# A change to a kernel

A Trainium2 kernel in raw Bass. Each change is traced through the code before it is run; then its result is given, and at the end why.

## The inputs

From the reference program:

~~~python
D_MODEL = 1024
BATCH = 1
SEQ = 256
DEPTH = 1
CONV_WIDTH = 512
CONV_K = 3
N_HEADS = 8
HEAD_DIM = 64
V_DIM = 2 * HEAD_DIM
ATTN_QK = N_HEADS * 2 * HEAD_DIM
ATTN_V = N_HEADS * V_DIM
Q_BLOCK = 128
N_BUCKETS = 32
MAX_DISTANCE = 128
N_EXPERTS = 32
TOP_K = 4
D_EXPERT = D_MODEL
SWIGLU_ALPHA = 1.702
SWIGLU_LIMIT = 7.0
MOE_BLOCK = 256
D_IN = 3 * CONV_WIDTH + 2 * ATTN_QK + ATTN_V + 2 * D_MODEL
EPS = 1e-6
kernel_name = "hybrid_conv_diffattn_moe_adaln_block"
_drawn_inputs = setup_inputs
def setup_inputs(seed: int = 0) -> dict:
    key = jax.random.key(seed)
    ks = jax.random.split(key, 32)
    f32 = jnp.float32
    L = DEPTH
    def nrm(k, shape, scale):
        return jax.random.normal(k, shape, f32) * scale
    return {
        'x': nrm(ks[0], (BATCH, SEQ, D_MODEL), 1.0),
        'c': nrm(ks[1], (BATCH, D_MODEL), 1.0),
        'w_ada': nrm(ks[2], (L, D_MODEL, 6 * D_MODEL), 0.5 * D_MODEL ** -0.5),
        'b_ada': nrm(ks[3], (L, 6 * D_MODEL), 0.02),
        'norm1_g': 1.0 + nrm(ks[4], (L, D_MODEL), 0.02),
        'norm2_g': 1.0 + nrm(ks[5], (L, D_MODEL), 0.02),
        'w_in': nrm(ks[6], (L, D_MODEL, D_IN), D_MODEL ** -0.5),
        'conv_w': nrm(ks[7], (L, CONV_K, CONV_WIDTH), CONV_K ** -0.5),
        'conv_b': nrm(ks[8], (L, CONV_WIDTH), 0.02),
        'w_out_conv': nrm(ks[9], (L, CONV_WIDTH, D_MODEL), CONV_WIDTH ** -0.5),
        'lambda_q1': nrm(ks[10], (L, HEAD_DIM), 0.1),
        'lambda_k1': nrm(ks[11], (L, HEAD_DIM), 0.1),
        'lambda_q2': nrm(ks[12], (L, HEAD_DIM), 0.1),
        'lambda_k2': nrm(ks[13], (L, HEAD_DIM), 0.1),
        'subln_g': 1.0 + nrm(ks[14], (L, V_DIM), 0.02),
        'w_o_attn': nrm(ks[15], (L, ATTN_V, D_MODEL), ATTN_V ** -0.5),
        'w_merge': nrm(ks[16], (L, D_MODEL, D_MODEL), D_MODEL ** -0.5),
        'w_router': nrm(ks[17], (L, D_MODEL, N_EXPERTS), D_MODEL ** -0.5),
        'b_router': nrm(ks[18], (L, N_EXPERTS), 0.01),
        'w_gate_up': nrm(ks[19], (L, N_EXPERTS, D_MODEL, 2 * D_EXPERT), D_MODEL ** -0.5),
        'b_gate_up': nrm(ks[20], (L, N_EXPERTS, 2 * D_EXPERT), 0.02),
        'w_down': nrm(ks[21], (L, N_EXPERTS, D_EXPERT, D_MODEL), D_EXPERT ** -0.5),
        'b_down': nrm(ks[22], (L, N_EXPERTS, D_MODEL), 0.02),
        'rel_bias_table': nrm(ks[23], (N_BUCKETS, N_HEADS), 0.5),
        'normf_g': 1.0 + nrm(ks[24], (D_MODEL,), 0.02),
    }
def setup_inputs(seed=0):
    import zlib
    import numpy as np
    out = dict(_drawn_inputs(seed))
    spreads = {}
    factors = {'norm1_g': 4.313,
     'norm2_g': 27.712,
     'conv_b': 57.152,
     'lambda_q1': 200.0,
     'lambda_q2': 200.0,
     'subln_g': 179.748,
     'b_router': 56.64,
     'b_gate_up': 64.0,
     'b_down': 200.0,
     'normf_g': 24.77,
     'lambda_k2': 6.813,
     'rel_bias_table': 7.046}
    for name, (base, spread) in spreads.items():
        noise = np.random.default_rng([zlib.crc32(name.encode()), seed]).standard_normal(out[name].shape)
        drawn = base * np.exp(spread * noise) if base else spread * noise
        out[name] = __import__('jax').numpy.asarray(drawn.astype(out[name].dtype))
    for name, factor in factors.items():
        out[name] = (out[name] * factor).astype(out[name].dtype)
    return out
~~~

## The kernel

This version passes the check below. Parts that the changes do not touch are left out, as marked.

~~~python
import math
from contextlib import ExitStack
import numpy as np
import concourse.bass as bass
from concourse import mybir
F32 = mybir.dt.float32
F32R = mybir.dt.float32r
I32 = mybir.dt.int32
ALU = mybir.AluOpType
ACT = mybir.ActivationFunctionType
AX = mybir.AxisListType.X
P = 128
D = 1024
S = 256
KD = D // P
# ... lines 16 to 23 left out
E = 32
TOPK = 4
F = 1024
CAP = 64
# ... lines 28 to 33 left out
SLOT = 2048
NSLOT = 6
UP_SLOTS = 4
TWICE = 4
ROUNDS = -(-S // CAP)
CATCH_UP = 8
LAST_PARTS = [(0, 0), (1, 0), (0, 1), (1, 1)]
# ... lines 41 to 47 stand in the diff
NSMALL = 1300
Q0, K0, V0, Q1, K1, V1, CB, CC, CU, GA0, GA1, GB0, GB1, OC0, OC1, WO0, WO1, MG0, MG1 = range(19)
PANEL_COL = {CB: 0, CC: 512, CU: 1024, Q0: 1536, Q1: 2048, K0: 2560, K1: 3072, V0: 3584, V1: 4096,
             GA0: 4608, GA1: 5120, GB0: 5632, GB1: 6144}
CHUNKS = [(p, j) for j in range(2) for p in (Q0, K0, V0)]
CHUNKS += [(p, j) for p in range(Q1, 19) for j in range(1 if p in (OC0, OC1) else 2)]
CHUNK_NO = {pj: n for n, pj in enumerate(CHUNKS)}
LAST_CHUNK = {p: CHUNK_NO[(p, 0 if p in (OC0, OC1) else 1)] for p in range(19)}
ADA_FROM = 3
STREAM = [("w", n) for n in range(ADA_FROM)]
_ada = [("ada", b, k) for b in (1, 2) for k in range(KD)]
# ... lines 59 to 62 left out
STAGE, WIDE, WIDE_UNTIL = 3, 5, 16
# ... lines 64 to 75 left out
STAGE_ORDER = sorted(range(STAGE), key=lambda b: _last[b])
STAGE_LAST = [STREAM[_last[b]][1] for b in STAGE_ORDER]
AFTER = {7: [("att", 0)], 8: [("att", 1)], 9: [("att", 2)], 10: [("att", 3)], 11: [("att", 4)], 12: [("att", 5)],
         13: [("att", 6)], 14: [("att", 7)], 15: [("att", 8)], 16: [("att", 9)], 17: [("att", 10)],
# ... lines 80 to 86 stand in the diff
    def value(self):
        return self.n if self.base is None else self.base + self.n
    def done(self, ins):
        self.n += 1
        return ins.then_inc(self.sem, 1)
    def wait(self):
        self.eng.wait_ge(self.sem, self.value())
def dap(ap, offset, dims):
    return bass.AP(tensor=ap.tensor, offset=ap.offset + offset, ap=dims)
def backward(ap, blocks):
    dims = [list(ap.ap[0])]
    if blocks > T:
        dims.append([T * P, blocks // T])
    return bass.AP(tensor=ap.tensor, offset=ap.offset + P - 1, ap=dims + [[P, T], [-1, P]])
def block_kernel(nc, x, c, w_ada, b_ada, norm1_g, norm2_g, w_in, conv_w, conv_b, w_out_conv,
                 lambda_q1, lambda_k1, lambda_q2, lambda_k2, subln_g, w_o_attn, w_merge,
                 w_router, b_router, w_gate_up, b_gate_up, w_down, b_down, rel_bias_table, normf_g,
                 consts, buckets, out):
    with ExitStack() as ctx:
        base = [(nc.sbuf_base + 31) // 32 * 32]
        def region(cols):
            cols = -(-cols // 8) * 8
            base[0] += 4 * cols
            return base[0] - 4 * cols
        def at(name, offset, cols, dt=F32):
            return nc.alloc_sbuf_tensor_at(name, [P, cols], dt, offset=offset)
        def sb(name, cols):
            return at(name, region(cols), cols)
        def sem(name):
            return ctx.enter_context(nc.semaphore(name))
        x_sb = sb("x_sb", T * D)[:, :].rearrange("p (t n) -> p t n", t=T)
        o_xn = region(2048)
# ... lines 119 to 121 left out
        o_q = region(2048)
        r_q = at("r_q", o_q, 2048)
        o_k = region(2048)
        r_k = at("r_k", o_k, 2048)
        r_v = sb("r_v", 2048)
        o_gb = region(2048)
        r_gb = at("r_gb", o_gb, 2048)
# ... lines 129 to 132 left out
        o_bias, o_conv, o_bp, o_gate = region(2048), region(2048), region(2048), region(4096)
        in_order = [region(SLOT) for _ in range(STAGE)]
        o_stage = [in_order[STAGE_ORDER.index(b)] for b in range(STAGE)]
        o_oh, o_ol = region(2048), region(2048)
        o_w = [region(SLOT) for _ in range(4)]
        o_hh, o_hl = region(2048), region(2048)
        assert base[0] <= nc.sbuf_usable_end
        r_bias = at("r_bias", o_bias, 2048)
        r_gate = at("r_gate", o_gate, 4096)
        r_conv = at("r_conv", o_conv, 2048)
        stage = [at(f"stage{n}", o, SLOT) for n, o in enumerate([*o_stage, o_gate, o_gate + 8192])]
        w_hi = [at(f"w_hi{n}", o_w[2 * n], SLOT, F32R)[:, :].rearrange("p (k n) -> p k n", k=4) for n in range(2)]
        w_lo = [at(f"w_lo{n}", o_w[2 * n + 1], SLOT, F32R)[:, :].rearrange("p (k n) -> p k n", k=4) for n in range(2)]
        x_hi = at("x_hi", o_hh, 2048, F32R)[:, :].rearrange("p (k n) -> p k n", k=KD)
        x_lo = at("x_lo", o_hl, 2048, F32R)[:, :].rearrange("p (k n) -> p k n", k=KD)
        o_hi = at("o_hi", o_oh, 2048, F32R)[:, :].rearrange("p (k n) -> p k n", k=KD)
        o_lo = at("o_lo", o_ol, 2048, F32R)[:, :].rearrange("p (k n) -> p k n", k=KD)
        b_parts = at("b_parts", o_bp, 2048, F32R)
        b_hi = b_parts[:, 0:1024].rearrange("p (k n) -> p k n", k=KC)
        b_lo = b_parts[:, 1024:2048].rearrange("p (k n) -> p k n", k=KC)
# ... lines 153 to 160 stand in the diff
        mT = r_q[:, :].rearrange("p (k n) -> p k n", k=KD)
        h_sb = r_q[:, :].rearrange("p (k n) -> p k n", k=KD)
        kT = r_k[:, :].rearrange("p (k n) -> p k n", k=H)
        x1T = r_v[:, :].rearrange("p (k n) -> p k n", k=KD)
# ... lines 165 to 167 left out
        ga = r_gate[:, 0:2048].rearrange("p (k n) -> p k n", k=KD)
        gb = r_gate[:, 2048:4096].rearrange("p (k n) -> p k n", k=KD)
        bada = r_bada[:, :].rearrange("p (b n) -> p b n", b=4)
        mod_q = [r_work[:, 512 * q:512 * q + 512] for q in range(2)]
        mod = [*mod_q, *(bada[:, b, :] for b in range(1, 4))]
# ... lines 173 to 179 left out
        cs32 = r_cu[:, 1288:1544].rearrange("p (k n) -> p k n", k=KD)
# ... lines 181 to 192 left out
        g_rows = r_cu[:, 512:1024]
# ... lines 194 to 199 left out
        ident = cst[:, C_ID:C_ID + 128]
        tri = cst[:, C_TRI:C_TRI + 128]
        ones = cst[:, C_ONE:C_ONE + 128]
# ... lines 203 to 214 left out
        a1 = piece(KD)
        a2 = piece(KD)
        wr = piece(KD * E).rearrange("p (k n) -> p k n", k=KD)
        g2n = piece(KD)
        wra = piece(KD * E).rearrange("p (k n) -> p k n", k=KD)
# ... lines 220 to 238 left out
        ntop = piece(T)
        wsum = piece(T)
        cntm = piece(1)
        over = piece(4)
# ... lines 243 to 249 stand in the diff
        stage_landed = [sem(f"stage{n}_landed") for n in range(WIDE)]
        slot_landed = [sem(f"slot{n}_landed") for n in range(NSLOT + TWICE)]
        ada_used, up_used, down_used = sem("ada_used"), sem("up_used"), sem("down_used")
        x_landed, rows_landed, ada_b_landed = sem("x_landed"), sem("rows_landed"), sem("ada_b_landed")
# ... lines 254 to 256 left out
        wr_landed, late_landed, nf_landed = sem("wr_landed"), sem("late_landed"), sem("nf_landed")
# ... lines 258 to 280 left out
        logits_done, lg_ready, ex_ready, mask_ready, pos_done, comb_ready, routed = (
            sem("logits_done"), sem("lg_ready"), sem("ex_ready"), sem("mask_ready"), sem("pos_done"),
            sem("comb_ready"), sem("routed"))
# ... lines 284 to 297 left out
        def slot(j, parity):
            return NSLOT + j if j < TWICE and parity else j
        def wait_slot(eng, j, m, parity):
            eng.wait_ge(slot_landed[slot(j, parity)], 16 * m + 16 if j < TWICE else 16 * (2 * m + parity) + 16)
# ... lines 302 to 307 left out
        def wait_front_used(eng, what):
            if what[0] == "ada":
                eng.wait_ge(ada_used, KD * what[1] + what[2] + 1)
# ... lines 311 to 321 left out
        def front_source(what, half=0):
            if what[0] == "ada":
                _, b, k = what
                return w_ada[0, P * k:P * k + P, SLOT * b:SLOT * b + SLOT]
            p, j = CHUNKS[what[1]]
            if what[1] < 2:
                first = win[:, 2 * what[1] + half, PANEL_COL[Q0]:PANEL_COL[Q0] + 512]
                return dap(first, 0, [list(first.ap[0]), [PANEL_COL[K0] - PANEL_COL[Q0], 2], [1, 512]])
# ... lines 330 to 334 left out
            return w[:, 4 * j:4 * j + 4, col:col + 512]
        block = ctx.enter_context(nc.Block())
        @block.sync
        def _(sp):
# ... lines 339 to 349 stand in the diff
            def ada_quarter(q):
                for c in range(2):
                    n = 2 * q + c
                    for j in range(4):
                        row = P * (4 * c + j)
                        src = w_ada[0, row:row + P, 0:SLOT].rearrange("p (g q n) -> p g q n", g=2, q=4)[:, :, q, :]
                        dst = ada_first[n][:, 512 * j:512 * j + 512].rearrange("p (g n) -> p g n", g=2)
                        sp.dma_start(dst, src).then_inc(first_landed[n], 16)
                    if n == 0:
                        sp.wait_ge(bada_cleared, 2)
                        for qq in range(2):
                            sp.dma_start(mod_q[qq][0:1, :].rearrange("p (g n) -> p g n", g=2),
                                         dap(b_ada, 256 * qq, [[0, 1], [1024, 2], [1, 256]])).then_inc(ada_b_landed, 16)
                    if n == 1:
                        for i, v in enumerate((lambda_q1, lambda_k1, lambda_q2, lambda_k2)):
                            sp.dma_start(lam_rows[:, i, :], v).then_inc(lam_landed, 16)
            def ada_half():
                for c in range(4):
                    n = 4 + c
                    if n >= 5:
                        sp.wait_ge(ada_used, n - 4)
                    for j in range(2):
                        row = P * (2 * c + j)
                        src = w_ada[0, row:row + P, 0:SLOT].rearrange("p (g h n) -> p g h n", g=2, h=2)[:, :, 1, :]
                        dst = ada_first[n][:, 1024 * j:1024 * j + 1024].rearrange("p (g n) -> p g n", g=2)
                        sp.dma_start(dst, src).then_inc(first_landed[n], 16)
                    if n == 4:
                        for g in range(2):
                            sp.dma_start(bada[32 * g:32 * g + 1, 1, :],
                                         dap(b_ada, 1024 * g + 512, [[0, 1], [1, 512]])).then_inc(ada_h_landed, 16)
            ada_quarter(0)
            for n, what in enumerate(STREAM):
                if what == ("w", 1):
                    ada_quarter(1)
                    sp.dma_start(table, rel_bias_table).then_inc(bias_in, 16)
                    sp.dma_start(hot, buckets).then_inc(bias_in, 16)
# ... lines 386 to 388 left out
                if BEFORE[n] is not None:
                    wait_front_used(sp, STREAM[BEFORE[n]])
                if what[0] == "ada":
                    dst = buf[:, :]
                elif what[1] < 2:
                    dst = buf[:, 1024:2048].rearrange("p (q n) -> p q n", q=2)
                    sp.dma_start(buf[:, 0:1024].rearrange("p (q n) -> p q n", q=2),
                                 front_source(what)).then_inc(landed, 16)
                else:
# ... lines 398 to 432 stand in the diff
                        sp.wait_ge(up_used, UP_SLOTS * i + (j + 1))
                    else:
                        sp.wait_ge(down_used, 2 * i + (j - UP_SLOTS + 1))
# ... lines 436 to 458 stand in the diff
                sp.wait_ge(y_out, n + 1)
                sp.dma_start(out_dram[t, :, cols], x_sb[:, t, cols]).then_inc(stored, 16)
            sp.wait_ge(stored, 16 * 2 * T)
        @block.gpsimd
        def _(pool):
            own = Steps(pool, pool_step)
            def root(dst, src, n, t=0):
                w = slice(t, t + src.shape[1])
                own.done(nc.gpsimd.tensor_scalar(padded[:, w], src, 1.0 / n, EPS, ALU.mult, ALU.add))
                own.wait()
                return nc.gpsimd.tensor_tensor(dst, padded[:, w], minus_half[:, w], ALU.pow)
            def root_of_halves(t):
                own.done(nc.gpsimd.tensor_tensor(stat[:, 4 + t:5 + t], stat[:, 4 + t:5 + t], stat[:, 6 + t:7 + t],
                                                 ALU.add))
                own.wait()
# ... lines 474 to 476 left out
            own.done(nc.gpsimd.memset(minus_half, -0.5))
# ... lines 478 to 499 left out
        def _(pe):
            pe.wait_ge(rows_landed, 16 * 6)
            pe.transpose(ps[:, 7, 0:NVEC], rows, ident[0:NVEC, 0:NVEC]).then_inc(vec_turned, 1)
# ... lines 503 to 513 left out
            def lam_column():
                pe.wait_ge(lam_out, 1)
                pe.matmul(ps[:, 7, 16:17], ones[0:1, :], lam_s[:, 4:5], start=True, stop=True).then_inc(lam_ready, 1)
            def ada_chunk(b, k):
# ... lines 518 to 521 left out
                for g in range(4):
                    m = pe.matmul(ps[32 * g:32 * g + 32, 6, :], cs32[:, k, :], buf[:, 512 * g:512 * g + 512],
                                  start=(k == 0), stop=(k == KD - 1))
                m.then_inc(ada_used, 1)
            def ada_quarter_chunk(q, c):
                if c == 0 and q == 0:
                    pe.wait_ge(c_ready, 1)
                elif c == 0:
# ... lines 530 to 538 left out
                pe.wait_ge(first_landed[4 + c], 32)
                for r in range(4):
                    m = pe.matmul(ps[32 * r:32 * r + 32, 6, :], cs32[:, 2 * c + r // 2, :],
                                  ada_first[4 + c][:, 512 * r:512 * r + 512], start=(c == 0), stop=(c == 3))
                m.then_inc(ada_used, 1)
# ... lines 544 to 550 stand in the diff
                        m = pe.matmul(ps[:, 7, 2 * j:2 * j + 2], row, pair_sum, start=True, stop=True)
                    else:
                        m = pe.transpose(ps[:, 7, j * P:j * P + P], pick, ident)
                m.then_inc(mod_turned, 1)
# ... lines 555 to 560 left out
            def product_pass(n, step):
# ... lines 562 to 567 left out
                elif step == 1:
# ... lines 569 to 588 left out
            def product(n):
# ... lines 590 to 605 left out
                for h in range(2):
# ... lines 607 to 626 left out
                    for group in groups:
                        for i, (out_ap, lhs, rhs) in enumerate(group):
                            first = group is groups[0] and j == 0 and i == 0
                            last = group is groups[-1] and ends and i == len(group) - 1
# ... lines 631 to 636 left out
            def attention(n):
                if n < H:
# ... lines 639 to 647 left out
                    for m in range(2):
                        q, k = qT[HD * m:HD * m + HD, n, :], kT[HD * m:HD * m + HD, n, :]
                        pe.matmul(ps[:, 2 + m, 0:P], q[:, 0:P], k[:, 0:P], start=True, stop=True)
                        mm = pe.matmul(ps[:, 2 + m, P:P + S], q[:, P:S], k, start=True, stop=True)
                    mm.then_inc(scores_done, 1)
                if 1 <= n <= H:
# ... lines 654 to 656 left out
                    for j in range(3):
                        mm = pe.transpose(ps[:, 4, j * P:j * P + P], attn[:, j * P:j * P + P], ident)
                    mm.then_inc(attn_turned, 1)
# ... lines 660 to 671 left out
                if 3 <= n <= H + 2:
# ... lines 673 to 676 left out
                    for t in range(T):
                        mm = pe.transpose(ps[:, 7, t * P:t * P + P], o_n[:, t, :], ident)
                    mm.then_inc(o_turned, 1)
            def mod_step(n):
# ... lines 681 to 692 left out
                for half in range(2):
                    r = 32 * (g + half)
                    mm = pe.matmul(ps[:, 6 + half, :], ones[r:r + 1, :], mod[b][r:r + 1, :], start=True, stop=True)
                mm.then_inc(gate_rows, 1)
            def turn_x1(half, t):
# ... lines 698 to 704 stand in the diff
                    pe.wait_ge(x1T_dve, 1)
                else:
                    pe.wait_ge(x1T_ready, 2 * half + t + 1)
                for k in range(4 * half, 4 * half + 4):
                    mm = pe.matmul(ps[:, 6 + t, 0:E], x1T[:, k, t * P:t * P + P], wra[:, k, :],
                                   start=(k == 0), stop=(k == KD - 1))
                if half:
                    mm.then_inc(logits_done, 1)
            for n in range(len(CHUNKS)):
# ... lines 714 to 730 left out
                elif n in (1, 3):
# ... lines 732 to 740 left out
                if n == ROUTER_BIAS:
                    pe.wait_ge(wra_ready, 1)
                    pe.wait_ge(gates_ready, 2)
                    pe.matmul(ps[:, 7, 0:E], ones, wsh, start=True, stop=True).then_inc(bias_r_done, 1)
# ... lines 745 to 758 left out
            def gate_up_bias(i):
                pe.wait_ge(gu_free, i + 1)
                pe.wait_ge(sel_ready, i + 1)
                for g in range(2):
                    for j in range(2):
                        rows_of = slice(64 * g + 32 * j, 64 * g + 32 * j + 32)
                        pe.matmul(ps[CAP * g:CAP * g + CAP, j, :], sel[rows_of], bgu[rows_of, :],
# ... lines 766 to 771 left out
            pe.matmul(ps[:, 2, E:2 * E], ones, mask[:, 0, :], start=True, stop=False)
            pe.matmul(ps[:, 2, E:2 * E], tri, mask[:, 1, :], start=False, stop=True).then_inc(pos_done, 1)
            pe.matmul(ps[:, 3, 0:E], ones, mask[:, 0, :], start=True, stop=False)
            pe.matmul(ps[:, 3, 0:E], ones, mask[:, 1, :], start=False, stop=True).then_inc(pos_done, 1)
            def gather():
                for t in range(T):
                    for half in range(2):
                        mm = pe.matmul(ps[CAP * half:CAP * half + CAP, 2, :], g_hot[:, t, :],
                                       x_sb[:, t, 512 * half:512 * half + 512], start=(t == 0), stop=(t == T - 1))
                mm.then_inc(gathered, 1)
# ... lines 782 to 788 stand in the diff
            gather()
            start_sum(1, 1)
            turn_gathered(0)
            pe.wait_ge(comb_ready, 2)
            pe.wait_ge(routed, 1)
            for t in range(T):
                mm = pe.transpose(ps[0:E, 3, S + t * P:S + t * P + P], comb[:, t, :], ident)
            mm.then_inc(comb_turned, 1)
# ... lines 797 to 804 left out
            final = pe.value_load(last_pair[0:1, 0:1], min_val=E // 2 - 1, max_val=ROUNDS * E // 2 - 1)
            def pair(m, last):
                for p in range(2):
                    i = 2 * m + p
                    pe.wait_ge(xg_ready, 2 * i + 1)
                    for k in range(KD):
                        if k == 2:
                            pe.wait_ge(xg_ready, 2 * i + 2)
                        if k == 2 and p == 1:
                            pe.wait_ge(wp_ready, i + 1)
# ... lines 815 to 822 stand in the diff
                                col = 2048 * (k % 2) + 1024 * g + 512 * j
                                mm = pe.matmul(ps[CAP * g:CAP * g + CAP, j, :], xg[:, 2 * (k % 4) + k // 4, :],
                                               buf[:, col:col + 512], start=False, stop=(k == KD - 1))
                        if k % 2 == 1:
                            mm.then_inc(up_used, 1)
                    if p == 0:
                        scatter(m)
                    if last and p == 1:
# ... lines 831 to 844 left out
                    for q in range(4):
                        mm = pe.transpose(ps[:, 3, q * P:q * P + P], act_sb[:, q * P:q * P + P], ident)
                    mm.then_inc(act_turned, 1)
                    if not (last and p == 1):
                        turn_gathered(i + 1)
                    pe.wait_ge(aT_ready, i + 1)
                    for q in range(F // P):
# ... lines 852 to 855 left out
                        for half in range(2):
                            col = 1024 * ch + 512 * half
                            mm = pe.matmul(ps[CAP * half:CAP * half + CAP, 3, :], aT[:, ch, CAP * g:CAP * g + CAP],
                                           expert[n][:, col:col + 512], start=(q == 0), stop=(q == F // P - 1))
                        if ch == 3:
                            mm.then_inc(down_used, 1)
# ... lines 862 to 870 left out
        def _(act):
            own = Steps(act, act_step)
            act.dma_start(rows[V_C:V_C + KD, :], c[0].rearrange("(k n) -> k n", n=P)).then_inc(rows_landed, 16)
            act.dma_start(rows[V_G1:V_G1 + KD, :], norm1_g[0].rearrange("(k n) -> k n", n=P)).then_inc(rows_landed, 16)
# ... lines 875 to 878 left out
            for t in range(T):
                act.wait_ge(x_landed, 16 * T)
                act.activation(xn[:, t, :], x_sb[:, t, :], ACT.Square, accum_out=stat[:, t:t + 1]).then_inc(sumsq, 1)
            act.wait_ge(vec_ready, 1)
            act.activation(csig, vecT[:, V_C:V_C + KD], ACT.Sigmoid).then_inc(csig_ready, 1)
# ... lines 884 to 897 left out
            def split(n):
# ... lines 899 to 901 left out
                src = front_chunk(STREAM.index(("w", n)))[0][:, :].rearrange("p (k n) -> p k n", k=4)
                act.activation(w_hi[n % 2], src, ACT.Copy).then_inc(hi_ready, 1)
            def evacuate(p, h):
                src = ps[:, panel_bank(p, h), :]
# ... lines 906 to 928 left out
            def attention(n):
# ... lines 930 to 942 left out
                if 2 <= n <= H + 1:
                    act.wait_ge(pv_done, n - 1)
                    for t in range(T):
                        ins = own.done(act.activation(junk[:, 0:P], ps[:, 5, t * P:t * P + P], ACT.Square,
                                                      accum_out=oss[:, t:t + 1]))
                        own.wait()
# ... lines 949 to 955 left out
            for n, (p, j) in enumerate(CHUNKS):
# ... lines 957 to 965 left out
                    h_parts()
                if n == 3:
                    for g in range(4):
                        act.dma_start(bada[32 * g:32 * g + 1, 2:4, :],
# ... lines 970 to 979 stand in the diff
                    act.wait_ge(ada_used, 5)
                    act.dma_start(bias_t, dap(scratch, 0, [[1, P], [384, H], [1, S]])).then_inc(bias_back, 16)
                for kind, step in AFTER.get(n, []):
                    if kind == "att":
# ... lines 984 to 988 left out
                if n == LATE_LOADS:
                    act.wait_ge(ada_used, 3 * KD)
# ... lines 991 to 1000 left out
            act.activation(scrap[:, 0:1], ones[:, 0:1], ACT.Exp)
            for half in range(2):
                for t in range(T):
# ... lines 1004 to 1006 left out
                    act.activation(junk2, x_sb[:, t, 512 * half:512 * half + 512], ACT.Square,
# ... lines 1008 to 1016 left out
            def read_gathered(i):
                act.wait_ge(gathered, i + 1)
                act.activation(g_rows, ps[:, 2, :], ACT.Copy).then_inc(gathered_read, 1)
            read_gathered(0)
            act.dma_start(nfb, dap(normf_g, 0, [[0, P], [1, D]])).then_inc(nf_landed, 16)
            act.wait_ge(routed, 1)
            final = act.value_load(last_pair[0:1, 0:1], min_val=E // 2 - 1, max_val=ROUNDS * E // 2 - 1)
# ... lines 1024 to 1042 left out
        def _(v):
# ... lines 1044 to 1050 left out
            own.wait()
            v.tensor_copy(cs32, csig.unsqueeze(2).broadcast_to([P, KD, 32])).then_inc(c_ready, 1)
            v.wait_ge(r_x_ready, 1)
            for t in range(T):
                normalise(xn[:, t, :], x_sb[:, t, :], stat[:, 2 + t:3 + t]).then_inc(xn_ready, 1)
# ... lines 1056 to 1058 left out
            own.wait()
            v.tensor_reduce(lam_s[:, 0:2], lam[:, :, 0, :], AX, ALU.add).then_inc(lam_exp, 1)
# ... lines 1061 to 1065 left out
            def bias_and_lam():
                v.wait_ge(lam_exp, 2)
                own.done(v.tensor_tensor(lam_s[:, 4:5], lam_s[:, 3:4], lam_s[:, 2:3], ALU.subtract))
                own.wait()
                v.tensor_scalar(lam_s[:, 4:5], lam_s[:, 4:5], -LAM_INIT, None, ALU.add).then_inc(lam_out, 1)
# ... lines 1071 to 1074 left out
            def mod_rows(b):
                v.wait_ge(ada_used, (2, 4, KD, 2 * KD, 3 * KD)[b])
# ... lines 1077 to 1079 left out
                v.tensor_tensor(mod[b], ps[:, 6, :], mod[b], ALU.add).then_inc(mod_ready, 1)
            def mod_cols(b):
                v.wait_ge(mod_turned, b + 1)
                if b < 2:
                    dst = modT[:, 0:16].rearrange("p (g q j) -> p g q j", g=2, q=4)[:, :, b, :]
                    src = ps[:, 7, 0:4].rearrange("p (g j) -> p g j", g=2)
                elif b == 2:
                    dst = modT[:, 0:16].rearrange("p (g h j) -> p g h j", g=2, h=2)[:, :, 1, :]
                    src = ps[:, 7, 0:8].rearrange("p (j g) -> p g j", g=2)
                else:
                    dst = modT[:, 16 * (b - 2):16 * (b - 1)].rearrange("p (g j) -> p g j", g=4)
                    src = ps[:, 7, :].rearrange("p (j g r) -> p g j r", j=4, r=32)[:, :, :, 0]
                v.tensor_copy(dst, src).then_inc(modT_ready, 1)
            def scale1(b):
                v.wait_ge(modT_ready, b + 1)
                ks = K_OF[b]
                v.scalar_tensor_tensor(out=a1[:, ks], in0=modT[:, M_SC1 + ks.start:M_SC1 + ks.stop], scalar=1.0,
                                       in1=vecT[:, V_G1 + ks.start:V_G1 + ks.stop],
                                       op0=ALU.add, op1=ALU.mult).then_inc(a1_ready, 1)
                v.wait_ge(a1_ready, b + 1)
            def h_parts(b):
# ... lines 1101 to 1110 left out
                own.wait()
                v.wait_ge(h_hi_ready, b + 1 if b < 2 else 4)
                v.tensor_tensor(x_lo[:, ks, :], h_sb[:, ks, :], x_hi[:, ks, :], ALU.subtract).then_inc(h_lo_ready, 1)
            def split(n):
                v.wait_ge(hi_ready, n + 1)
                src = front_chunk(STREAM.index(("w", n)))[0][:, :].rearrange("p (k n) -> p k n", k=4)
                v.tensor_tensor(w_lo[n % 2], src, w_hi[n % 2], ALU.subtract).then_inc(lo_ready, 1)
            def attention(n, between):
                if n < H:
# ... lines 1120 to 1128 left out
                    own.wait()
# ... lines 1130 to 1140 left out
                if n < H:
                    v.wait_ge(exp_done, n + 1)
                    own.done(v.reciprocal(inv, sums))
                    own.wait()
                    own.done(v.tensor_scalar(inv[:, 1:4:2], inv[:, 1:4:2], nlam, None, ALU.mult))
                    own.wait()
# ... lines 1147 to 1150 left out
                    own.wait()
                    if n >= 1:
                        v.wait_ge(attn_turned, n)
                    for b in range(2):
                        ins = v.scalar_tensor_tensor(out=attn[:, segs[b]], in0=logit[:, 0, segs[b]],
# ... lines 1156 to 1172 left out
            def router_weights():
                v.wait_ge(modT_ready, 5)
                v.wait_ge(wr_landed, 48)
                own.done(v.scalar_tensor_tensor(out=a2, in0=modT[:, M_SC2:M_SC2 + KD], scalar=1.0,
                                                in1=g2n, op0=ALU.add, op1=ALU.mult))
                own.wait()
                own.done(v.tensor_tensor(wra, wr, modT[:, M_SH2:M_SH2 + KD].unsqueeze(2).broadcast_to([P, KD, E]),
                                         ALU.mult))
                own.wait()
                own.done(v.tensor_reduce(wsh, wra.rearrange("p k n -> p n k"), AX, ALU.add))
                own.wait()
                v.tensor_tensor(wra, wr, a2.unsqueeze(2).broadcast_to([P, KD, E]), ALU.mult).then_inc(wra_ready, 1)
# ... lines 1185 to 1192 left out
            def conv_tap(j):
                wait_evacuated(v, CU, 0)
                wait_evacuated(v, CU, 1)
                own.wait()
# ... lines 1197 to 1210 left out
            def merge_b(p, h):
# ... lines 1212 to 1216 left out
                v.tensor_tensor(mT[:, 2 * q:2 * q + 2, :], mT[:, 2 * q:2 * q + 2, :], g, ALU.add).then_inc(m_ready, 1)
# ... lines 1218 to 1221 left out
            def residual(half, t):
# ... lines 1223 to 1228 left out
                v.tensor_tensor(x_sb[:, t, cols], x_sb[:, t, cols], tmp, ALU.add).then_inc(x1_ready, 1)
# ... lines 1230 to 1235 left out
            for n, (p, j) in enumerate(CHUNKS):
# ... lines 1237 to 1274 left out
                if n == CONV_TAPS[-1]:
                    own.wait()
# ... lines 1277 to 1283 left out
                if n == ROUTER_BIAS + 1:
                    v.wait_ge(bias_r_done, 1)
                    v.tensor_tensor(brb, brb, ps[:, 7, 0:E], ALU.add).then_inc(bias_r_ready, 1)
# ... lines 1287 to 1290 left out
            def select(e):
                src = quad[:, bass.ds(e, 1)] if not isinstance(e, int) else quad[:, e:e + 1]
                v.tensor_copy(sel, src.broadcast_to([P, CAP])).then_inc(sel_ready, 1)
            select(0)
            v.tensor_copy(scrap[:, 1:2], ones[:, 0:1]).then_inc(gu_free, 1)
# ... lines 1296 to 1303 left out
            own.wait()
            for t in range(T):
                own.done(v.max(top[:, t, :], lg[t][:, 0:E]))
            own.wait()
            own.done(v.tensor_copy(rep[:, :, 0:TOPK], top[:, :, 0:TOPK]))
            v.tensor_scalar(ntop, top[:, :, 0], -1.0, None, ALU.mult).then_inc(lg_ready, 1)
            own.wait()
            for t in range(T):
                own.done(v.match_replace(left[:, t, :], rep[:, t, :], lg[t], -TAKEN))
            own.wait()
# ... lines 1314 to 1318 left out
            own.wait()
            own.done(v.tensor_reduce(wsum, ex, AX, ALU.add))
            own.wait()
            own.done(v.reciprocal(wsum, wsum))
            own.wait()
# ... lines 1324 to 1326 left out
            own.done(v.scalar_tensor_tensor(out=posm, in0=ps[:, 2, 0:2 * E].rearrange("p (t n) -> p t n", t=T),
                                            scalar=1.0, in1=mask, op0=ALU.add, op1=ALU.mult))
            own.wait()
# ... lines 1330 to 1334 left out
            def tokens_in():
# ... lines 1336 to 1338 left out
                src = ps[:, 2, :].rearrange("p (q h n) -> p q h n", q=4, h=2)
                for qs in (slice(0, 2), slice(2, 4)):
                    own.done(v.tensor_tensor(dst[:, qs], src[:, qs], per_chunk(a2, qs), ALU.mult))
                    own.wait()
                    v.tensor_tensor(dst[:, qs], dst[:, qs], per_chunk(modT[:, M_SH2:M_SH2 + KD], qs),
                                    ALU.add).then_inc(xg_ready, 1)
            gather_hot(0)
            v.wait_ge(pos_done, 2)
            own.done(v.tensor_reduce(cntm, ps[:, 3, 0:E], AX, ALU.max))
            own.wait()
            own.done(v.tensor_scalar(over[:, 0:ROUNDS - 1], thr, cntm, None, ALU.is_lt))
            own.wait()
            own.done(v.tensor_reduce(last_f, over[:, 0:ROUNDS - 1], AX, ALU.add))
# ... lines 1352 to 1358 stand in the diff
            v.wait_ge(zeroed, 2)
            v.tensor_copy(st[0:E, :], ps[0:E, 3, S:2 * S]).then_inc(st_ready, 1)
            own.wait()
            final = v.value_load(last_pair[0:1, 0:1], min_val=E // 2 - 1, max_val=ROUNDS * E // 2 - 1)
            def ready(m, p, last):
                i = 2 * m + p
                e, e_next = (2 * m + p) % E, (2 * m + p + 1) % E
                if not (last and p == 1):
# ... lines 1367 to 1376 left out
                own.done(v.tensor_scalar(posm[:, :, bass.ds(e, 1)], posm[:, :, bass.ds(e, 1)], float(-CAP), None,
                                         ALU.add))
            ready(0, 0, False)
            before, per_pair = own.n, 2 * 4
            def pair(m, last):
                for p in range(2):
# ... lines 1383 to 1386 left out
                    v.wait_ge(up_used, UP_SLOTS * (i + 1))
# ... lines 1388 to 1395 left out
                    own.wait()
# ... lines 1397 to 1405 left out
                    for half in range(2):
                        rows_in = slice(CAP * half, CAP * half + CAP)
                        ins = v.tensor_tensor(y2[CAP * p:CAP * p + CAP, 512 * half:512 * half + 512],
# ... lines 1409 to 1462 left out
~~~

## The check

Each version is built for the chip and then run in the instruction-level simulator with its race detector on. The run must end, and the outputs must be finite and agree with the reference within bounds. A version can fail by a data race, a semaphore race, a deadlock, NaN or inf, wrong values, a read of memory that it has not written, or a refusal by the build. The simulator fills memory that was never written with NaN and refuses most reads of bytes that still belong to an earlier tile.

## Change 1, to the kernel above

~~~diff
--- before.py
+++ after.py
@@ -41,7 +41,7 @@
 V_G1, V_CB, V_CW, V_SUB, V_C = 0, 8, 12, 24, 25
 NVEC = 33
 K_OF = [slice(0, 2), slice(2, 4), slice(4, 8)]
-PAIRS = [slice(2 * P * (k // 2) + k % 2, 2 * P * (k // 2) + 2 * P, 2) for k in range(4)]
+FOURS = [slice(k, 4 * P, 4) for k in range(4)]
 M_SH1, M_SC1, M_SH2, M_SC2 = 0, 8, 24, 32
 C_ID, C_TRI, C_ONE, C_IOTA, C_THR, C_PAIR, C_FOUR, C_QUAD = 0, 128, 256, 384, 448, 452, 454, 455
 NCONST = 455 + 32
@@ -80,7 +80,8 @@
          19: [("modt", 0)], 20: [("modt", 1)], 21: [("modt", 2)], 22: [("modt", 3)]}
 LATE_LOADS = 20
 CONV_TAPS, CONV_HI, CONV_LO, ROUTER_WEIGHTS, ROUTER_BIAS, BDOWN_SCALED = (18, 19, 20), 23, 24, 23, 25, 27
-EARLY = {11: 0, 28: 1, 33: 2}
+EARLY = {11: 2, 28: 0, 33: 1}
+REST = [6, 3, 4, 5, 7, 8, 9]
 class Steps:
     def __init__(self, eng, sem):
         self.eng, self.sem, self.n, self.base = eng, sem, 0, None
@@ -153,8 +154,10 @@
         r_bada = at("r_bada", o_bp, 2048)
         ada_first = [at(f"ada_first{n}", o, SLOT)
                      for n, o in enumerate([o_oh, o_ol, o_k, o_gb, o_bias, o_oh, o_ol, o_k])]
-        order = [o_xn, o_bias, o_bp, o_oh, o_q, o_gate + 8192, in_order[1], o_w[0], o_w[2], o_hh]
+        order = [o_bias, o_bp, o_xn, o_q, o_gate + 8192, in_order[1], o_oh, o_w[0], o_w[2], o_hh]
         expert = [at(f"expert{n}", o, 2 * SLOT) for n, o in enumerate(order)]
+        blocks = [at(f"block{n}", order[2 * n], 4 * SLOT) for n in range(len(order) // 2)]
+        assert all(order[n + 1] == order[n] + 8 * SLOT for n in range(0, len(order), 2))
         xn = r_xn[:, :].rearrange("p (t n) -> p t n", t=T)
         hT = r_ht[:, :].rearrange("p (k n) -> p k n", k=KD)
         qT = r_q[:, :].rearrange("p (k n) -> p k n", k=H)
@@ -243,7 +246,7 @@
         last_f = piece(1)
         scrap = piece(3)
         junk2 = r_cu[:, 0:512]
-        last_pair = at("last_pair", region(8), 1, I32)
+        last_pair = at("last_pair", region(8), 2, I32)
         ps = ctx.enter_context(nc.psum_tensor("ps", [P, 8, 512], F32))
         scratch = nc.dram_tensor("bias_rows", (H, 384), F32, kind="Internal").ap()
         first_landed = [sem(f"first{n}_landed") for n in range(KD)]
@@ -339,11 +342,18 @@
             def load_slot(j, e, parity):
                 n = slot(j, parity)
                 if j < UP_SLOTS:
-                    src = w_gate_up[0, e, 2 * P * j:2 * P * j + 2 * P, :].rearrange("(p k) n -> p (k n)", k=2)
+                    d = 4 * P * (j // 2)
+                    src = w_gate_up[0, e, d:d + 4 * P, :].rearrange("(p h k) n -> p h (k n)", h=2, k=2)[:, j % 2, :]
                 else:
                     d = (j - UP_SLOTS) * 4 * P
                     src = w_down[0, e, d:d + 4 * P, :].rearrange("(p k) n -> p (k n)", k=4)
                 sp.dma_start(expert[n][:, :], src).then_inc(slot_landed[n], 16)
+            def load_block(b, e, parity):
+                d = 4 * P * b
+                src = w_gate_up[0, e, d:d + 4 * P, :].rearrange("(p k) n -> p (k n)", k=4)
+                for part in range(2):
+                    n, rows_of = slot(2 * b + part, parity), slice(64 * part, 64 * part + 64)
+                    sp.dma_start(blocks[slot(2 * b, parity) // 2][rows_of, :], src[rows_of]).then_inc(slot_landed[n], 16)
             for t in range(T):
                 sp.dma_start(x_sb[:, t, :], x_dram[t]).then_inc(x_landed, 16)
             sp.dma_start(cst[:, :], consts).then_inc(rows_landed, 16)
@@ -398,35 +408,36 @@
                     dst = buf[:, :].rearrange("p (k n) -> p k n", k=4)
                 sp.dma_start(dst, front_source(what, 1)).then_inc(landed, 16)
                 early = EARLY.get(what[1]) if what[0] == "w" else None
-                if early == 0:
+                if early == 2:
                     sp.wait_ge(x_turned, 1)
                     sp.wait_ge(h_hi_ready, 4)
                     sp.wait_ge(h_lo_ready, 3)
-                elif early == 1:
+                elif early == 0:
                     sp.wait_ge(scores_read, H)
                     sp.wait_ge(conv_lo, 1)
-                elif early == 2:
+                elif early == 1:
                     wait_product(sp, OC1, 1)
                     wait_evacuated(sp, OC1, 1)
                 if early is not None:
                     load_slot(early, 0, 0)
-            for j in range(len(EARLY), NSLOT + TWICE):
-                if j == 3:
+            for n in REST:
+                if n == 6:
                     wait_product(sp, WO1, 1)
-                elif j == 4:
+                elif n == 3:
                     sp.wait_ge(m_lo, 4)
-                elif j == 5:
+                elif n == 4:
                     sp.wait_ge(m_ready, 4)
                     sp.wait_ge(lo_ready, STAGE_LAST[0] + 1)
-                elif j == 6:
+                elif n == 5:
                     sp.wait_ge(lo_ready, STAGE_LAST[2] + 1)
-                elif j == 7:
+                elif n == 7:
                     sp.wait_ge(half_done, 2 * (len(CHUNKS) - 1))
                 else:
                     wait_product(sp, MG1, 1)
-                load_slot(j % NSLOT, j // NSLOT, j // NSLOT)
+                load_slot(n % NSLOT, n // NSLOT, n // NSLOT)
             sp.wait_ge(routed, 1)
             final = sp.value_load(last_pair[0:1, 0:1], min_val=E // 2 - 1, max_val=ROUNDS * E // 2 - 1)
+            ahead_of_final = sp.value_load(last_pair[0:1, 1:2], min_val=E // 2 - 2, max_val=ROUNDS * E // 2 - 2)
             def rest_of_next(i, parity):
                 for j in range(TWICE, NSLOT):
                     if j < UP_SLOTS:
@@ -436,23 +447,33 @@
                     load_slot(j, (i + 1) % E, 1 - parity)
             def first_of_second(i, parity):
                 some_of_second(i, parity, 0, TWICE)
+            def blocks_of_second(i, parity):
+                for b in range(2):
+                    sp.wait_ge(up_used, UP_SLOTS * i + 2 * b + 2)
+                    load_block(b, (i + 2) % E, parity)
             def some_of_second(i, parity, first, end):
                 for j in range(first, end):
                     sp.wait_ge(up_used, UP_SLOTS * i + (j + 1))
                     load_slot(j, (i + 2) % E, parity)
-            with sp.Fori(0, CATCH_UP) as m:
+            for p in range(2):
+                first_of_second(p, p)
+                rest_of_next(p, p)
+            with sp.Fori(1, CATCH_UP) as m:
                 for p in range(2):
-                    first_of_second(2 * m + p, p)
+                    blocks_of_second(2 * m + p, p)
                     rest_of_next(2 * m + p, p)
             for n in range(TWICE):
                 i, ahead = 2 * CATCH_UP + n, TWICE - n
                 some_of_second(i, n % 2, 0, ahead)
                 rest_of_next(i, n % 2)
                 some_of_second(i, n % 2, ahead, TWICE)
-            with sp.Fori(CATCH_UP + TWICE // 2, final) as m:
+            with sp.Fori(CATCH_UP + TWICE // 2, ahead_of_final) as m:
                 for p in range(2):
                     rest_of_next(2 * m + p, p)
-                    first_of_second(2 * m + p, p)
+                    blocks_of_second(2 * m + p, p)
+            for p in range(2):
+                rest_of_next(2 * ahead_of_final + p, p)
+                first_of_second(2 * ahead_of_final + p, p)
             rest_of_next(2 * final, 0)
             for n in range(2 * T):
                 t, cols = n // 2, slice(512 * (n % 2), 512 * (n % 2) + 512)
@@ -544,7 +565,7 @@
             def mod_turn(b):
                 for j in range(4):
                     row = mod[b][:, j * P:j * P + P]
-                    pick = mod[b][:, PAIRS[j]]
+                    pick = mod[b][:, FOURS[j]]
                     if b < 2:
                         m = pe.matmul(ps[:, 7, j:j + 1], row, four_sum, start=True, stop=True)
                     elif b == 2:
@@ -698,7 +719,7 @@
                 pe.wait_ge(x1_ready, 2 * half + t + 1)
                 for k in range(4):
                     mm = pe.transpose(ps[:, 2 + 2 * t + half, k * P:k * P + P],
-                                      x_sb[:, t, 512 * half:512 * half + 512][:, PAIRS[k]], ident)
+                                      x_sb[:, t, 512 * half:512 * half + 512][:, FOURS[k]], ident)
                 mm.then_inc(x1_turned, 1)
             def route(half, t):
                 if half and t:
@@ -782,7 +803,7 @@
             def turn_gathered(i):
                 pe.wait_ge(gathered_read, i + 1)
                 for q in range(4):
-                    mm = pe.transpose(ps[:, 2, q * P:q * P + P], g_rows[:, PAIRS[q]], ident)
+                    mm = pe.transpose(ps[:, 2, q * P:q * P + P], g_rows[:, FOURS[q]], ident)
                 mm.then_inc(gather_done, 1)
             start_sum(1, 0)
             pe.wait_ge(hot_ready, 1)
@@ -815,8 +836,10 @@
                             for t in range(T):
                                 mm = pe.transpose(ps[:, 2, t * P:t * P + P], wp[:, t, :], ident)
                             mm.then_inc(wp_turned, 1)
-                        if k % 2 == 0:
+                        if k % 4 == 0 or last and k % 2 == 0:
                             wait_slot(pe, k // 2, m, p)
+                        if k % 4 == 0 and not last:
+                            wait_slot(pe, k // 2 + 1, m, p)
                         buf = expert[slot(k // 2, p)]
                         for j in range(2):
                             for g in range(2):
@@ -970,10 +993,10 @@
                                       dap(b_ada, SLOT + 512 * g,
                                           [[0, 1], [SLOT, 2], [1, 512]])).then_inc(ada_rest_landed, 16)
                 if n == 5:
-                    act.dma_start(wr.rearrange("p (h s) n -> p h (s n)", s=2),
-                              w_router[0].rearrange("(h p s) n -> p h (s n)", p=P, s=2)).then_inc(wr_landed, 16)
-                    act.dma_start(g2n.rearrange("p (h s) -> p h s", s=2),
-                              dap(norm2_g, 0, [[2, P], [2 * P, KD // 2], [1, 2]])).then_inc(wr_landed, 16)
+                    act.dma_start(wr.rearrange("p (h s) n -> p h (s n)", s=4),
+                              w_router[0].rearrange("(h p s) n -> p h (s n)", p=P, s=4)).then_inc(wr_landed, 16)
+                    act.dma_start(g2n.rearrange("p (h s) -> p h s", s=4),
+                              dap(norm2_g, 0, [[4, P], [4 * P, KD // 4], [1, 4]])).then_inc(wr_landed, 16)
                     act.dma_start(brb, dap(b_router, 0, [[0, P], [1, E]])).then_inc(wr_landed, 16)
                 if n == BIAS_AFTER:
                     act.wait_ge(bias_out, 16)
@@ -1352,7 +1375,12 @@
             own.wait()
             own.done(v.tensor_scalar(last_f, last_f, float(E // 2), float(E // 2 - 1), ALU.mult, ALU.add))
             own.wait()
-            v.tensor_copy(last_pair[0:1, :], last_f[0:1, :]).then_inc(routed, 1)
+            own.done(v.tensor_scalar(over[:, 0:1], last_f, -1.0, None, ALU.add))
+            own.wait()
+            own.done(v.tensor_copy(last_pair[0:1, 0:1], last_f[0:1, :]))
+            own.done(v.tensor_copy(last_pair[0:1, 1:2], over[0:1, 0:1]))
+            own.wait()
+            v.tensor_copy(scrap[:, 2:3], ones[:, 0:1]).then_inc(routed, 1)
             v.wait_ge(gather_done, 1)
             tokens_in()
             v.wait_ge(comb_turned, 1)
~~~

### Trace

1. Hunks in order.
 - `PAIRS` becomes `FOURS` (column stride 4).
 - `EARLY` is renumbered and `REST` is new.
 - `order` is permuted; `blocks` (8192 columns) and an assert are added.
 - `last_pair` gets two columns.
 - `load_slot` takes rows by fours; `load_block` is new.
 - The front loads use the new slot numbers.
 - SP loads `ahead_of_final`; its expert loops are peeled and use blocks.
 - `mod_turn`, the x1 transposes and `turn_gathered` use `FOURS`.
 - PE slot waits are regrouped.
 - `wr` and `g2n` load with s=4.
 - `over[:, 0:1]`, `last_pair` and `scrap[:, 2:3]` are written before `routed`.

2. Is each slice 128 long? `slice(k, 4 * P, 4)` gives k, k+4, ..., 508+k. For k=3 that is 3..511, so 128 entries. The largest index, 511, stays in the 512 columns.

3. Layout of chunks. The x1 transpose for half, k puts feature 512·half+4p+k in chunk 4·half+k. `w_router` as "(h p s) n" with s=4 puts row 512h+4p+s in chunk 4h+s. `g2n` by `[[4, P], [4 * P, 2], [1, 4]]` reads 4p+512h+s. These agree.

4. Does `modT` agree? For b=3 and 4, row 32g of `mod[b]` holds 512 values. Column 4p+j goes to partition p, and `mod_cols` stores it at 16(b-2)+4g+j. SH2 (24..31) and SC2 (32..39) are therefore feature 512g'+4p+j in chunk 4g'+j. `a2`, `wra` and `wsh` see one layout. For b<=2 `row` is used, not `pick`, so SH1 and SC1 keep theirs.

5. Gathered tokens. Transpose q puts feature 512·half+4p+q at `ps[:, 2, q*P + 64*half + c]`. PE reads `xg[:, 2 * (k % 4) + k // 4, :]`, so k=4·half+q. The destination expression of `tokens_in` is left out, but the visible source view is (q h n), unchanged. Bank 2's use is unchanged as well.

6. Weights for k: `buf` is slot j=k//2 and the column base is 2048·(k%2). `load_slot` gives row 512(j//2)+4p+2(j%2)+(k%2). For k=5: j=2, base 512, offset 2·0+1=1, feature 512+4p+1, which is half 1, q=1. For k=7: j=3, offset 3. For k=2: j=1, offset 2. All match step 5.

7. Block layout. A partition of a block has 4·2048 = 8192 columns, k=0,1 in the first 16384 bytes and k=2,3 in the next. With the second slot placed 8·2048 = 16384 bytes on, this equals two `load_slot` images. Addresses: o_bias to o_bp is two 8192-byte regions. o_gate+8192 to in_order[1] is half a gate plus in_order[0]. o_oh to o_w[0] and o_w[2] to o_hh are two regions each. o_xn to o_q crosses lines 119 to 121, left out; `r_ht` is the one region whose allocation is unprinted there. The former slot at o_xn was gated on `x_turned` and the h parts, which fits xn plus hT. The distance itself is not printed.
 Parity 1: slot(0)=6 gives blocks[3], slot(2)=8 gives blocks[4], matching order[6..9].

8. Are the front loads still gated per region? Slot 2 (o_xn) at chunk 11 has the x_turned/h waits; slot 0 (o_bias) at 28 has scores_read/conv_lo; slot 1 (o_bp) at 33 has OC1. `REST`: 6 is o_oh with WO1, 3 is o_q with m_lo, 4 is the gate half with m_ready, 5 is in_order[1] with lo_ready, 7 is o_w[0] with half_done, then 8 and 9. Each region keeps its earlier wait and time. `load_slot(6 % 6, 1, 1)` fills slot 6 with expert 1; 3, 4, 5 carry expert 0. All ten slots are filled.

9. Can PE read half a block? Part 0 (partitions 0..63 of both slots) increments slot 2b; part 1 increments slot 2b+1. Each wait alone would be too little. At k=0 and k=4 with `last` false, PE waits on both `k // 2` and `k // 2 + 1`, values 16m+16, before any matmul of that block. That covers k=0..3 and k=4..7.
 The last pair waits only its own slot at each even k, so its data must come from `load_slot`. Pair `final` is filled from i+2 = 2·final+p, that is i = 2·ahead_of_final+p, by `first_of_second`. Closed, given ahead_of_final = final-1.

10. Is that value right? With no overflow, last_f = 0·16+15 = 15 and over[:,0:1] = 14; with the most rounds, 63 and 62. The SP bounds are 14 and 62. Overwriting `over[:, 0:1]` comes after an `own.wait()` that follows the reduction reading it. Both copies to `last_pair` are counted and waited on before the scrap copy increments `routed`, so SP, PE and ACT read finished values. Later own counts use `own.n`. `region(8)` has 32 bytes for two int32. `scrap` has three columns; any other use of column 2 is left out.

11. Trips on SP. Peeled: i=0,1 with `load_slot`. Fori(1, 8): i=2..15 with blocks. Catch-up: i=16..19. Fori(10, 14) at the minimum: i=20..27. Tail: i=28,29, then `rest_of_next(30, 0)`. This is the former cover, once each.
 Slot counts: initially 16; i=0 brings slot 0 to 32, awaited at m=1; block at i=2 brings it to 48, awaited at m=2.

12. Overwrite safety. For i=2, b=0 the wait is up_used>=10. PE has counted 8 for experts 0 and 1, and 10 means both slots of block 0 are used. For b=1 it is 12. A prior load of either slot has landed, since PE waited on both semaphores before those matmuls. So no slot semaphore takes two DMAs in flight, the hazard the Trainium skill's DMA page describes for a shared semaphore.

13. Does grouping block progress? In Fori(1, 8), `blocks_of_second(2)` waits for expert 2's gate-up matmuls; that expert's gate-up slots came at i=0, and its down weights in 4, 5 came at i=1. `rest_of_next` then waits down_used 5 and 6 from the same expert. PE needs expert 3 next, already loaded apart from slots 4, 5. No cycle. The later loop does rest first, which also needs only expert i.

14. DMA legality: 64 partitions from 0 or 64, 32 KiB contiguous per row, 64 divisible by 16, few descriptors. The source is cut on dim 0 only.

15. No fault follows from printed lines. The riskiest access is PE reading rows 64..127 of slot 2b, landed under slot 2b+1's semaphore; `wait_slot(pe, k // 2 + 1, m, p)` closes it, with load_slot feeding the last pair. Residual doubt lies in the unprinted o_xn distance and scrap column 2. A pass is expected.

Verdict before the run: it passes the check (chance of passing: 87 in 100).

### Result

The version read memory that it had not written, or went out of bounds.

~~~text
RuntimeError: Attempt to read data for sbuf tensor expert0_86 (id: 43) accessed memory that's potentially conflicting with
  - block0_96 (line 113, 
~~~

## Trying a fix

The message refuses a read through `expert0` because of `block0`; line 113 is `return nc.alloc_sbuf_tensor_at(...)`, reached for `block0`, and the rest is cut. The change allocates `blocks[0]` at `order[0]`, over `expert[0]` and `expert[1]`, as another tensor. `blocks_of_second(2, 0)` calls `load_block(0, 4, 0)`, which writes `block0`; PE then takes that weight at m=2 from `buf = expert[slot(k // 2, p)]`. Addresses and waits agree, but the bytes belong to `block0`. Blocks 1, 3 and 4 have the same slip. The PE body also reads slots filled by `load_slot`, so both loaders and PE need one tensor per address. Making each `expert[n]` a half of `blocks[n // 2]` supplies that and keeps the block DMA; changing only PE's reads would break the slot loads.

~~~diff
--- before.py
+++ after.py
@@ -156,6 +156,6 @@
                      for n, o in enumerate([o_oh, o_ol, o_k, o_gb, o_bias, o_oh, o_ol, o_k])]
         order = [o_bias, o_bp, o_xn, o_q, o_gate + 8192, in_order[1], o_oh, o_w[0], o_w[2], o_hh]
-        expert = [at(f"expert{n}", o, 2 * SLOT) for n, o in enumerate(order)]
         blocks = [at(f"block{n}", order[2 * n], 4 * SLOT) for n in range(len(order) // 2)]
+        expert = [blocks[n // 2][:, 2 * SLOT * (n % 2):2 * SLOT * (n % 2) + 2 * SLOT] for n in range(len(order))]
         assert all(order[n + 1] == order[n] + 8 * SLOT for n in range(0, len(order), 2))
         xn = r_xn[:, :].rearrange("p (t n) -> p t n", t=T)
~~~

Each weight is now written and read through one block tensor, at the same bytes, for slots 0 to 9, and the adjacency assert already held. No space, semaphore or count changes. The new risk is in the front: slot 2 is loaded at chunk 11 while the other half of its block still lies over live q data. This passes if ownership follows written bytes, as the check's wording suggests, and fails if a write claims a whole tensor. A later hidden fault remains possible. Chance of passing: 85 in 100.

The patched version passed the check.

The pass bears out the cause and shows that the early load of slot 2, beside live data at `o_q`, does not claim its whole block. Bytes, addresses, DMAs and waits stay as they were, so the patch only quiets the check while the program does the same. It gives up no overlap and no part of the change, and covers all five blocks. The patched version was not run on a chip.

## Why change 1 failed

The deciding rule is the stated check's: it refuses most reads of bytes that still belong to another tile. The message and the patched pass fit bytes going with the tensor that last wrote them, even where the addresses match. Before the change `load_slot` wrote `expert[n]` and PE read `expert[n]`, so each slot had one tensor. Only the checker objects: the assert fixes the second slot 8 * SLOT bytes on and PE waits for both parts, so a chip would see the same addresses and data (not run).

The trace in hindsight. Step 7 is right about the layout but stops too early. It found that a block "equals two `load_slot` images" and treated equal addresses as enough. Steps 9 and 12 then checked the waits and left the name aside. No step asked under which tensor PE reads what `load_block` wrote. Its destination is `blocks[slot(2 * b, parity) // 2][rows_of, :]`, the reader uses `expert[slot(k // 2, p)]`, and two separate `at(...)` calls create them. Together with the stated check, that gave the result before any run.

Step 15 took the cross-semaphore read of partitions 64..127 as the riskiest access, but what the check refuses is the tensor's name and not the order. Its claim that no fault follows from printed lines is therefore false. The doubt in step 7 about the distance from o_xn to o_q was settled by the assert, which held when the version was built. The counts in steps 9, 11, 12 and 13 hold on recount, and the patched version passed with them unchanged.

To carry over. When a change adds a second allocation over existing bytes, check that each later read uses the tensor that last wrote those bytes, or a slice of it. Matching addresses and complete waits do not satisfy this checker.
